# A change to a kernel

A Trainium2 kernel in Tile. Each change is traced through the code before it is run; then its result is given, and at the end why.

## The inputs

From the reference program:

~~~python
D_MODEL = 1024
BATCH = 1
SEQ = 2048
DEPTH = 1
MIX_WIDTH = D_MODEL
ATTN_WIDTH = MIX_WIDTH // 2
HEAD_DIM = 64
N_HEADS = ATTN_WIDTH // HEAD_DIM
SSM_WIDTH = MIX_WIDTH - ATTN_WIDTH
SSM_GROUP = 16
N_SSM_GROUPS = SSM_WIDTH // SSM_GROUP
STATE_DIM = 64
Q_BLOCK = 128
D_FF = ((8 * D_MODEL // 3 + 127) // 128) * 128
CONV_WIDTH = 3
IN_COLS = 3 * ATTN_WIDTH + N_HEADS + SSM_WIDTH
N_MOD = 6
EPS = 1e-6
NEG_INF = -1e30
kernel_name = "fox_s5_hymba_convffn_adaln"
_drawn_inputs = setup_inputs
def setup_inputs(seed: int = 0) -> dict:
    key = jax.random.key(seed)
    ks = jax.random.split(key, 26)
    f32 = jnp.float32
    nrm = lambda k, shp, s: jax.random.normal(k, shp, f32) * s
    L, D, G, P, C = DEPTH, D_MODEL, N_SSM_GROUPS, STATE_DIM, SSM_GROUP
    a_im_base = math.pi * jnp.arange(P, dtype=f32)
    return {
        "x": nrm(ks[0], (BATCH, SEQ, D), 1.0),
        "c": nrm(ks[1], (BATCH, D), 1.0),
        "w_ada": nrm(ks[2], (L, D, N_MOD * D), 0.5 * D ** -0.5),
        "b_ada": nrm(ks[3], (L, N_MOD * D), 0.02),
        "g_mix": 1.0 + nrm(ks[4], (L, D), 0.02),
        "w_in": nrm(ks[5], (L, D, IN_COLS), D ** -0.5),
        "b_fgate": 3.0 + nrm(ks[6], (L, N_HEADS), 0.5),
        "a_re": -0.5 + nrm(ks[7], (L, G, P), 0.01),
        "a_im": a_im_base + nrm(ks[8], (L, G, P), 0.01),
        "log_dt": jax.random.uniform(ks[9], (L, G), f32, math.log(1e-3), math.log(1e-1)),
        "ssm_b_re": nrm(ks[10], (L, G, P, C), (2 * C) ** -0.5),
        "ssm_b_im": nrm(ks[11], (L, G, P, C), (2 * C) ** -0.5),
        "ssm_c_re": nrm(ks[12], (L, G, C, P), (2 * P) ** -0.5),
        "ssm_c_im": nrm(ks[13], (L, G, C, P), (2 * P) ** -0.5),
        "d_skip": nrm(ks[14], (L, G, C), 1.0),
        "w_glu": nrm(ks[15], (L, G, C, C), C ** -0.5),
        "b_glu": nrm(ks[16], (L, G, C), 0.02),
        "g_attn_out": 1.0 + nrm(ks[17], (L, ATTN_WIDTH), 0.02),
        "g_ssm_out": 1.0 + nrm(ks[18], (L, SSM_WIDTH), 0.02),
        "w_out": nrm(ks[19], (L, MIX_WIDTH, D), MIX_WIDTH ** -0.5),
        "g_ffn": 1.0 + nrm(ks[20], (L, D), 0.02),
        "w_up": nrm(ks[21], (L, D, 2 * D_FF), D ** -0.5),
        "conv_w": nrm(ks[22], (L, CONV_WIDTH, D_FF), CONV_WIDTH ** -0.5),
        "conv_b": nrm(ks[23], (L, D_FF), 0.02),
        "w_down": nrm(ks[24], (L, D_FF, D), D_FF ** -0.5),
        "g_final": 1.0 + nrm(ks[25], (D,), 0.02),
    }
def setup_inputs(seed=0):
    import zlib
    import numpy as np
    out = dict(_drawn_inputs(seed))
    spreads = {}
    factors = {'g_mix': 8.0,
     'a_re': 64.0,
     'a_im': 27.464,
     'log_dt': 34.68,
     'ssm_b_re': 37.496,
     'ssm_b_im': 41.488,
     'ssm_c_re': 35.288,
     'ssm_c_im': 40.336,
     'b_glu': 8.0,
     'g_attn_out': 25.982,
     'g_ssm_out': 24.509,
     'g_ffn': 8.0,
     'conv_b': 23.362,
     'g_final': 7.878}
    for name, (base, spread) in spreads.items():
        noise = np.random.default_rng([zlib.crc32(name.encode()), seed]).standard_normal(out[name].shape)
        drawn = base * np.exp(spread * noise) if base else spread * noise
        out[name] = __import__('jax').numpy.asarray(drawn.astype(out[name].dtype))
    for name, factor in factors.items():
        out[name] = (out[name] * factor).astype(out[name].dtype)
    return out
~~~

## The kernel

This version passes the check below. Parts that the changes do not touch are left out, as marked.

~~~python
import itertools
import math
from contextlib import ExitStack, contextmanager
import numpy as np
import concourse.bass as bass
import concourse.tile as tile
from concourse import mybir
from concourse.masks import make_identity
from concourse._compat import with_exitstack
F32 = mybir.dt.float32
F32R = mybir.dt.float32r
BF16 = mybir.dt.bfloat16
# ... lines 13 to 16 left out
PSUM = bass.MemoryType.PSUM
DRAM = bass.MemoryType.DRAM
P = 128
S = 2048
D = 1024
KT = D // P
NB = 4
TB = S // NB
H = 8
NG = 32
NPAIR = NG // 2
DFF = 2816
# ... lines 29 to 35 left out
XB = 6
OPD = 0
RT = 1
# ... lines 39 to 56 left out
    for cc, (c0, n) in enumerate(((1024, 256), (1280, 256), (1536, 264), (1800, 256))):
# ... lines 58 to 60 left out
class Weights:
# ... lines 62 to 93 left out
    def get_kept(self, off, n):
# ... lines 95 to 104 left out
        self.nc.scalar.copy(hi[:, :n], raw[:, :n])
        return hi, lo
@with_exitstack
def hybrid_layer(ctx, tc, x, c_t, w_ada, b_col, gains, w_flat, bf_row, a_re, a_im, log_dt,
                 sb_re, sb_im, sc_re, sc_im, dskip, glu, bglu, conv, out):
    nc = tc.nc
    V, A, G, T, Q = nc.vector, nc.scalar, nc.gpsimd, nc.tensor, nc.sync
    const = ctx.enter_context(tc.tile_pool(name="const", bufs=1))
    wpool = ctx.enter_context(tc.tile_pool(name="w", bufs=2))
    small = ctx.enter_context(tc.tile_pool(name="small", bufs=4))
# ... lines 115 to 130 left out
    ones = const.tile([P, 1], F32, name="ones")
    G.memset(ones, 1.0)
# ... lines 133 to 146 left out
    bcol = const.tile([P, 48], F32, name="bcol")
    Q.dma_start(bcol, b_col)
    ct = const.tile([P, 8], F32, name="ct")
    Q.dma_start(ct, c_t)
    mod = {k: const.tile([P, 8], F32, name=f"mod_{k}") for k in ("gm", "sm", "tm", "gf", "sf", "tf")}
    ss_att = const.tile([P, 4 * NB], F32, name="ss_att")
    r_x = ct
# ... lines 154 to 164 left out
        V.tensor_scalar(out=i, in0=v.bitcast(I32), scalar1=1, scalar2=None, op0=ALU.logical_shift_right)
        V.tensor_scalar(out=i, in0=i, scalar1=-1.0, scalar2=RSQRT_MAGIC, op0=ALU.mult, op1=ALU.add)
# ... lines 167 to 175 left out
    sil = const.tile([P, 8], F32, name="sil")
    A.activation(sil, ct, AF.Tanh, scale=0.5)
    V.tensor_scalar(out=sil, in0=sil, scalar1=1.0, scalar2=0.5, op0=ALU.add, op1=ALU.mult)
    V.tensor_tensor(out=sil, in0=sil, in1=ct, op=ALU.mult)
    def dt(name, shape):
        return dram.tile(shape, F32, name=name)
    qb_d = [dt(f"qb{b}", [H // 2, 2, P, TB]) for b in range(NB)]
    kb_d = [dt(f"kb{b}", [H // 2, 2, P, TB]) for b in range(NB)]
    cum_d = dt("cum", [2, H, S])
    v_d = [dt(f"v{b}", [4, P, H, 2, 64]) for b in range(NB)]
    u_d = dt("u_d", [S, 512])
    att_d = [dt(f"att{b}", [4, P, TB]) for b in range(NB)]
    ssm_d = [dt(f"ssm{b}", [TB, 512]) for b in range(NB)]
# ... lines 189 to 194 stand in the diff
    vfu_slots, qk_slots, out_slots, up_slots, dn_slots = [], [], [], [], []
    for _, n, _, kn in _in_slots():
        vfu_slots.append((off, n * kn, n)); off += P * n * kn
    for _ in range(8):
        qk_slots.append((off, 1024)); off += P * 1024
    for _ in range(8):
        out_slots.append((off, 1024)); off += P * 1024
# ... lines 202 to 208 left out
    def opened(stack, name, **kw):
        return stack.enter_context(tc.tile_pool(name=name, reuse_waits="tile", **kw))
# ... lines 211 to 214 left out
    vq_psum = opened(vqp_ctx, "vq_ps", bufs=1, space=PSUM, side="right")
    in_ctx = ExitStack()
    qs_psum = in_ctx.enter_context(tc.tile_pool(name="qs_ps", bufs=1, space=PSUM))
    in_ps = in_ctx.enter_context(tc.tile_pool(name="in_ps", bufs=1, space=PSUM))
    xp = in_ctx.enter_context(tc.tile_pool(name="x", bufs=3))
    st = in_ctx.enter_context(tc.tile_pool(name="stage", bufs=2))
    def proj_ps():
        return in_ps.tile([P, 512], F32, name="proj_ps", tag="proj", bufs=4)
    def misc_ps():
        return in_ps.tile([P, 512], F32, name="misc_ps", tag="misc", bufs=1)
    def prep_ps():
        return in_ps.tile([P, 512], F32, name="prep_ps", tag="prep", bufs=1)
    def vq_ps():
        return vq_psum.tile([P, 512], F32, name="vq_ps", tag="vq", bufs=1)
    def pair_ps(pool):
        n = itertools.count()
        return lambda: vq_ps() if next(n) % 2 else pool.tile([P, 512], F32, name="qs_ps", tag="qs", bufs=1)
# ... lines 232 to 248 left out
    def ada_first(between):
        ps_fns = (vq_ps, lambda: qs_psum.tile([P, TB], F32, name="ada_ps", tag="qs", bufs=1))
        for hf in range(2):
            cols, js = slice(hf * TB, (hf + 1) * TB), slice(hf * 4, hf * 4 + 4)
            ps = ps_fns[hf]()
            for k in range(KT):
                nm = "h_lo" if hf == 0 else "h_hi"
                wt = hp.tile([P, TB], F32, name="wada", tag=nm, bufs=9)
# ... lines 257 to 270 stand in the diff
            wt = xp.tile([P, D], F32, name="wada", tag="xt", bufs=XB)
            Q.dma_start(wt, w_ada[sec, k])
            if k == 0:
                E.tensor_scalar(out=acc, in0=wt, scalar1=sil[:, 0:1], scalar2=None, op0=ALU.mult)
            else:
                E.scalar_tensor_tensor(out=acc, in0=wt, scalar=sil[:, k : k + 1], in1=acc, op0=ALU.mult, op1=ALU.add)
        return acc
    def ada_col(acc, ps_fn, sec, dst, j0=0, n=8):
        ps = ps_fn()
        for j in range(n):
            T.matmul(ps[:, j : j + 1], lhsT=acc[:, j * P : (j + 1) * P], rhs=ones[:, 0:1], start=True, stop=True)
        c0 = sec * 8 + j0
        V.tensor_tensor(out=dst, in0=ps[:, 0:n], in1=bcol[:, c0 : c0 + n], op=ALU.add)
    def fold_gain(dst, g0):
        V.scalar_tensor_tensor(out=dst, in0=dst, scalar=1.0, in1=gain[:, g0 : g0 + 8], op0=ALU.add, op1=ALU.mult)
    sq_pool = [xp]
    def sum_squares(acc, first, src, cols, eng, tmp=None):
        if first:
            A.activation(acc[:, cols], src, AF.Square)
        else:
            sq = sq_pool[-1].tile([P, TB], F32, name="sq", tag="sq", bufs=2)[:, cols] if tmp is None else tmp
            A.activation(sq, src, AF.Square)
            eng.tensor_tensor(out=acc[:, cols], in0=acc[:, cols], in1=sq, op=ALU.add)
    def sq_acc():
        return sq_pool[-1].tile([P, TB], F32, name="sq_acc", tag="sq_acc", bufs=2)
    def token_sums(ps, acc, s0, n):
        for i in range(n):
            T.matmul(ps[:, i : i + 1], lhsT=acc[:, (s0 + i) * P : (s0 + i + 1) * P], rhs=ones[:, 0:1],
                     start=True, stop=True)
    def over_channels(ps, r, n):
        for i in range(n):
            T.transpose(ps[:, i * P : (i + 1) * P], r[:, i : i + 1].broadcast_to([P, P]), ident)
    def norm_sums(acc, ps_fn, late=False):
        ps = ps_fn()
        token_sums(ps, acc, 0, 4)
        return rsqrt_mean(ps[:, 0:4], 4, D, late)
    def norm_factor(acc, ps_fn, direct=False, late=False):
        return spread(norm_sums(acc, ps_fn, late), ps_fn, direct)
    def spread(r, ps_fn, direct=False):
        ps = ps_fn()
        over_channels(ps, r, 4)
        if direct:
            return ps
        rt = sq_pool[-1].tile([P, TB], F32, name="rt", tag="rt", bufs=RT)
        A.copy(rt, ps)
        return rt
    def h_parts():
        return [hp.tile([P, TB], F32R, name=f"h_{nm}", tag=f"h_{nm}", bufs=9) for nm in ("hi", "lo")]
    def split_h(f, shift=None, parts=None):
        hi, lo = parts or h_parts()
        if shift is None:
            A.copy(hi, f)
            V.tensor_tensor(out=lo, in0=f, in1=hi.bitcast(F32), op=ALU.subtract)
        else:
            A.activation(hi, f, AF.Identity, bias=shift)
            V.scalar_tensor_tensor(out=lo, in0=f, scalar=shift, in1=hi.bitcast(F32), op0=ALU.add, op1=ALU.subtract)
# ... lines 327 to 329 left out
    def modulate(rows, rt, scale, shift, keep=None):
        res = []
        for k in range(KT):
            f = h_f()
            V.scalar_tensor_tensor(out=f, in0=rows[k // 2][:, k % 2], scalar=scale[:, k : k + 1], in1=rt,
                                   op0=ALU.mult, op1=ALU.mult)
            if keep is not None:
                Q.dma_start(keep[k], f)
            res.append(split_h(f, shift[:, k : k + 1]))
        return res
    def load_x(b):
        rows, acc = [], sq_acc()
        for j in range(4):
            xt = xp.tile([P, 2, TB], F32, name="xt", tag="xt", bufs=XB)
            Q.dma_start(xt, x[b, j])
# ... lines 345 to 354 stand in the diff
        for k in range(KT):
            hi, lo = h_parts()
            f, sc = rows[k // 2][:, k % 2], mod["gm"][:, k : k + 1]
            A.activation(hi, f, AF.Copy, scale=sc)
            V.scalar_tensor_tensor(out=lo, in0=f, scalar=sc, in1=hi.bitcast(F32), op0=ALU.mult, op1=ALU.subtract)
            res.append((hi, lo))
        return res
    sm_hl = [st.tile([P, 8], F32R, name=f"sm_{nm}", bufs=1) for nm in ("hi", "lo")]
    bf2 = st.tile([P, H], F32, name="bf2", bufs=1)
    cmask = st.tile([P, 16], F32, name="cmask", bufs=1)
    V.reduce_max(out=cmask, in_=ident.rearrange("k (r c) -> k c r", r=8), axis=AX.X)
    def u_shifts(wu):
        A.copy(sm_hl[0], mod["sm"])
        V.tensor_tensor(out=sm_hl[1], in0=mod["sm"], in1=sm_hl[0].bitcast(F32), op=ALU.subtract)
        for cc in (2, 3):
# ... lines 370 to 372 left out
            for k in range(KT):
                wh, wl = (t[:, (k % 4) * n : (k % 4 + 1) * n] for t in sl[k // 4])
                lh, ll = (t[:, k : k + 1].broadcast_to([P, P]) for t in sm_hl)
                for j, (lt, rt) in enumerate(((lh, wh), (lh, wl), (ll, wh))):
                    T.matmul(ps[:, 0:n], lhsT=lt, rhs=rt, start=(k == 0 and j == 0), stop=(k == KT - 1 and j == 2))
            c0 = 8 if cc == 2 else 0
            if cc == 2:
                V.tensor_tensor(out=bf2, in0=ps[:, 0:8], in1=bf, op=ALU.add)
            t = st.tile([P, 256], F32, name="ust", tag="ust").rearrange("p (g c) -> p g c", c=16)
            V.tensor_tensor(out=t, in0=ps[:, c0 : c0 + 256].rearrange("p (g c) -> p g c", c=16),
                            in1=cmask.unsqueeze(1).broadcast_to([P, 16, 16]), op=ALU.mult)
# ... lines 384 to 392 left out
    def token_rows(pss, h, s0, sl, n):
        for k in range(KT):
            hi, lo = h[k]
            wh, wl = sl[k // 4]
            c0 = (k % 4) * n
            for i, ps in enumerate(pss):
                ts = slice((s0 + i) * P, (s0 + i + 1) * P)
                lh, ll = hi[:, ts], lo[:, ts]
                for j, (lt, rt) in enumerate(((lh, wh), (lh, wl), (ll, wh))):
# ... lines 402 to 408 stand in the diff
            pss = [proj_ps() for _ in range(4)] if (b, cc) in ((2, 2),) else [None] * 4
            if pss[0] is not None:
                token_rows(pss, h, 0, sl, n)
            for s, ps in enumerate(pss):
                if ps is None:
                    ps = proj_ps()
# ... lines 415 to 424 stand in the diff
                copy(ust, ps[:, c0 : c0 + 256])
                t0 = b * TB + s * P
                Q.dma_start(u_d[t0 : t0 + P, (cc - 2) * 256 : (cc - 1) * 256], ust)
        return h
    def proj_qkv(b, h, vq_ps, hook=None, each=iter(())):
        def qk(ms):
            ws = [weights.get(*qk_slots[m]) for m in ms]
            pss = [vq_ps() for _ in ms]
            for k in range(KT):
                hi, lo = h[k]
                for (wh, wl), ps in zip(ws, pss):
                    a, bb = wh[:, k * P : (k + 1) * P], wl[:, k * P : (k + 1) * P]
                    for i, (lt, rt) in enumerate(((a, hi), (a, lo), (bb, hi))):
                        mark[0] = T.matmul(ps, lhsT=lt, rhs=rt, start=(k == 0 and i == 0), stop=(k == KT - 1 and i == 2))
            for m, ps in zip(ms, pss):
# ... lines 440 to 442 left out
                A.activation(hi, ps, AF.Copy, scale=sc)
# ... lines 444 to 454 left out
        for cc in range(2):
            sl = [weights.get(*vfu_slots[cc * 2 + kh][:2]) for kh in range(2)]
            for s in range(4):
                ps = vq_ps()
# ... lines 459 to 461 left out
                A.copy(vst[:, :, 0, :], pv)
# ... lines 463 to 473 left out
        V.tensor_scalar(out=xx, in0=src, scalar1=88.0, scalar2=-170.0, op0=ALU.min, op1=ALU.max)
        V.tensor_scalar(out=n, in0=xx, scalar1=LOG2E, scalar2=MAGIC, op0=ALU.mult, op1=ALU.add)
        V.tensor_scalar(out=n, in0=n, scalar1=MAGIC, scalar2=None, op0=ALU.subtract)
        V.scalar_tensor_tensor(out=r, in0=n, scalar=-LN2_HI, in1=xx, op0=ALU.mult, op1=ALU.add)
        V.scalar_tensor_tensor(out=r, in0=n, scalar=-LN2_LO, in1=r, op0=ALU.mult, op1=ALU.add)
        cs = [1.0 / 5040, 1.0 / 720, 1.0 / 120, 1.0 / 24, 1.0 / 6, 0.5, 1.0]
        V.tensor_scalar(out=p, in0=r, scalar1=cs[0], scalar2=cs[1], op0=ALU.mult, op1=ALU.add)
# ... lines 481 to 483 left out
        V.tensor_tensor(out=p, in0=p, in1=r, op=ALU.mult)
        V.tensor_scalar(out=p, in0=p, scalar1=1.0, scalar2=None, op0=ALU.add)
        V.tensor_scalar(out=e, in0=n, scalar1=0.5, scalar2=MAGIC, op0=ALU.mult, op1=ALU.add)
        V.tensor_scalar(out=e, in0=e, scalar1=MAGIC, scalar2=None, op0=ALU.subtract)
        V.tensor_tensor(out=n, in0=n, in1=e, op=ALU.subtract)
# ... lines 489 to 494 left out
    bf = const.tile([P, H], F32, name="bf")
    Q.dma_start(bf, bf_row)
    f_all = st.tile([P, 16, H], F32, name="f_all", bufs=1)
    def forget():
        shp = [P, P]
        slots = [t[:, i * P : (i + 1) * P] for t in (xp.tile([P, D], F32, name="fg", tag="xt", bufs=XB) for _ in range(2))
                 for i in range(8)]
        def tl(nm, d=F32):
            return slots.pop().bitcast(d) if d != F32 else slots.pop()
        off_m = tl("off_m")
        G.memset(off_m, 1.0)
        ov = off_m.rearrange("p (h t) -> p h t", h=H)
        G.affine_select(out=ov, in_=ov, pattern=[[-16, H], [0, 16]], compare_op=ALU.is_ge, fill=0.0, base=0,
                        channel_multiplier=1)
# ... lines 509 to 517 stand in the diff
        V.reciprocal(out=q, in_=q)
        V.tensor_tensor(out=q, in0=q, in1=e, op=ALU.mult)
        V.tensor_tensor(out=s2, in0=q, in1=q, op=ALU.mult)
        V.tensor_scalar(out=y, in0=s2, scalar1=1.0 / 17, scalar2=1.0 / 15, op0=ALU.mult, op1=ALU.add)
        for m in (13, 11, 9, 7, 5, 3, 1):
            V.tensor_tensor(out=y, in0=y, in1=s2, op=ALU.mult)
            V.tensor_scalar(out=y, in0=y, scalar1=1.0 / m, scalar2=None, op0=ALU.add)
        V.scalar_tensor_tensor(out=y, in0=y, scalar=-2.0, in1=q, op0=ALU.mult, op1=ALU.mult)
        V.scalar_tensor_tensor(out=y, in0=z, scalar=0.0, in1=y, op0=ALU.min, op1=ALU.add)
        ps = misc_ps()
# ... lines 528 to 530 left out
        V.tensor_tensor_scan(out=cum, data0=ones.broadcast_to([P, P]), data1=lf, initial=0.0, op0=ALU.mult, op1=ALU.add)
        ps2 = misc_ps()
# ... lines 533 to 535 left out
        V.tensor_scalar(out=cum, in0=cum, scalar1=offs, scalar2=-1.0, op0=ALU.add, op1=ALU.mult)
        chi, clo = tl("hi", F32R), tl("lo", F32R)
        V.tensor_copy(chi, cum)
        V.tensor_tensor(out=clo, in0=cum, in1=chi.bitcast(F32), op=ALU.subtract)
# ... lines 540 to 545 left out
        V.tensor_scalar(out=n, in0=w, scalar1=2.0 / math.pi, scalar2=MAGIC, op0=ALU.mult, op1=ALU.add)
        V.tensor_scalar(out=n, in0=n, scalar1=MAGIC, scalar2=None, op0=ALU.subtract)
# ... lines 548 to 555 left out
        V.tensor_scalar(out=r, in0=r, scalar1=0.8, scalar2=-0.8, op0=ALU.min, op1=ALU.max)
        V.tensor_tensor(out=r2, in0=r, in1=r, op=ALU.mult)
        V.tensor_scalar(out=sp, in0=r2, scalar1=1.0 / 362880, scalar2=-1.0 / 5040, op0=ALU.mult, op1=ALU.add)
# ... lines 559 to 561 left out
        V.tensor_tensor(out=sp, in0=sp, in1=r, op=ALU.mult)
        V.tensor_scalar(out=cp, in0=r2, scalar1=-1.0 / 3628800, scalar2=1.0 / 40320, op0=ALU.mult, op1=ALU.add)
# ... lines 564 to 566 left out
        V.tensor_scalar(out=q, in0=n, scalar1=0.25, scalar2=MAGIC, op0=ALU.mult, op1=ALU.add)
        V.tensor_scalar(out=q, in0=q, scalar1=MAGIC, scalar2=-4.0, op0=ALU.subtract, op1=ALU.mult)
        V.tensor_tensor(out=q, in0=q, in1=n, op=ALU.add)
        V.tensor_scalar(out=q, in0=q, scalar1=2.0, scalar2=-2.0, op0=ALU.min, op1=ALU.max)
        V.scalar_tensor_tensor(out=t, in0=q, scalar=-1.0, in1=q, op0=ALU.mult, op1=ALU.max)
        V.tensor_scalar(out=n, in0=t, scalar1=-1.0, scalar2=2.0, op0=ALU.mult, op1=ALU.add)
        V.tensor_tensor(out=q, in0=q, in1=n, op=ALU.mult)
        V.tensor_scalar(out=t, in0=t, scalar1=-1.0, scalar2=1.0, op0=ALU.mult, op1=ALU.add)
        V.tensor_tensor(out=sn, in0=q, in1=cp, op=ALU.mult)
        V.tensor_tensor(out=n, in0=t, in1=sp, op=ALU.mult)
        V.tensor_tensor(out=sn, in0=sn, in1=n, op=ALU.add)
        V.tensor_tensor(out=cn, in0=t, in1=cp, op=ALU.mult)
        V.tensor_tensor(out=n, in0=q, in1=sp, op=ALU.mult)
        V.tensor_tensor(out=cn, in0=cn, in1=n, op=ALU.subtract)
# ... lines 581 to 588 left out
    def ssm_tables(pp):
        misc_ps = prep_ps
# ... lines 591 to 607 left out
        V.tensor_tensor(out=zr, in0=ar, in1=dtt, op=ALU.mult)
        V.tensor_tensor(out=zi, in0=ai, in1=dtt, op=ALU.mult)
# ... lines 610 to 616 left out
        V.tensor_tensor(out=lr[:, 1, :], in0=e1, in1=wc, op=ALU.mult)
        V.tensor_tensor(out=li[:, 1, :], in0=e1, in1=ws, op=ALU.mult)
        for m in (1, 2, 4):
            fr = lr[:, m : m + 1, :].broadcast_to([P, m, NPAIR])
            fi = li[:, m : m + 1, :].broadcast_to([P, m, NPAIR])
            cmul(V, lr[:, m + 1 : 2 * m + 1, :], li[:, m + 1 : 2 * m + 1, :], lr[:, 1 : m + 1, :], li[:, 1 : m + 1, :],
                 fr, fi, t8[:, 0:m, :])
        V.tensor_tensor(out=r8, in0=e1, in1=e1, op=ALU.mult)
        V.tensor_tensor(out=r8, in0=r8, in1=r8, op=ALU.mult)
        V.tensor_tensor(out=r8, in0=r8, in1=r8, op=ALU.mult)
        nr, den, fr, fi = tl("nr"), tl("den"), tl("fr"), tl("fi")
        V.tensor_scalar(out=nr, in0=lr[:, 1, :], scalar1=1.0, scalar2=None, op0=ALU.subtract)
        ni = li[:, 1, :]
        V.tensor_tensor(out=den, in0=ar, in1=ar, op=ALU.mult)
        V.tensor_tensor(out=t4, in0=ai, in1=ai, op=ALU.mult)
        V.tensor_tensor(out=den, in0=den, in1=t4, op=ALU.add)
        V.reciprocal(out=den, in_=den)
        V.tensor_tensor(out=fr, in0=nr, in1=ar, op=ALU.mult)
        V.tensor_tensor(out=t4, in0=ni, in1=ai, op=ALU.mult)
        V.tensor_tensor(out=fr, in0=fr, in1=t4, op=ALU.add)
        V.tensor_tensor(out=fr, in0=fr, in1=den, op=ALU.mult)
        V.tensor_tensor(out=fi, in0=ni, in1=ar, op=ALU.mult)
        V.tensor_tensor(out=t4, in0=nr, in1=ai, op=ALU.mult)
        V.tensor_tensor(out=fi, in0=fi, in1=t4, op=ALU.subtract)
        V.tensor_tensor(out=fi, in0=fi, in1=den, op=ALU.mult)
# ... lines 642 to 661 left out
        for j in range(8):
            A.copy(lrr[:, j, :], lr[:, 7 - j, :])
            A.copy(lir[:, j, :], li[:, 7 - j, :])
# ... lines 665 to 667 left out
        for i0, tr_, ti_ in ((3, pl_re, pl_im), (7, ph_re, ph_im)):
            G.memset(tr_[:, :, 0:1], 1.0)
            G.memset(ti_[:, :, 0:1], 0.0)
            for i in range(4):
                m = 1 << i
                shp = [P, NPAIR, m]
                cmul(V, tr_[:, :, m : 2 * m], ti_[:, :, m : 2 * m], tr_[:, :, 0:m], ti_[:, :, 0:m],
                     wr[i + i0].unsqueeze(2).broadcast_to(shp), wi[i + i0].unsqueeze(2).broadcast_to(shp), pt8[:, :, 0:m])
        def batches(marks):
# ... lines 677 to 679 left out
            for q in range(4):
                with tc.issue_after(marks[q].ins):
                    qs = slice(4 * q, 4 * q + 4)
                    td = tab_d[q].rearrange("q p n -> p q n")
                    def powers(t, n):
                        return t.rearrange("p m q -> p q m")[:, qs, :].unsqueeze(3).broadcast_to([P, 4, n, 16])
                    def coef(t, n):
                        return t[:, qs, :].unsqueeze(2).broadcast_to([P, 4, n, 16])
                    rt = tl("rt", [P, 2, 16, 16])
# ... lines 689 to 692 left out
                    cmul(V, e_re, e_im, coef(bbr, 8), coef(bbi, 8), powers(lrr, 8), powers(lir, 8),
                         rt.rearrange("p q a b -> p (q a b)").rearrange("p (q m c) -> p q m c", q=4, m=8))
                    for r0 in range(0, 4, 2):
# ... lines 696 to 698 left out
                        hr_, hi_, lr_, li_ = (t[:, ps_, :].unsqueeze(d).broadcast_to(shp)
                                              for t, d in ((ph_re, 3), (ph_im, 3), (pl_re, 2), (pl_im, 2)))
                        cmul(V, c_t_, s_t_, hr_, hi_, lr_, li_, rt)
                        G.dma_start(td[:, r0 : r0 + 2, 256:512], c_t_.rearrange("p q a b -> p q (a b)"))
                        G.dma_start(td[:, r0 : r0 + 2, 512:768], s_t_.rearrange("p q a b -> p q (a b)"))
                    for half in range(2):
                        ps = misc_ps()
# ... lines 706 to 713 left out
                        V.tensor_tensor(out=dg, in0=ident[0:16, 0:16].unsqueeze(1).broadcast_to([16, 4, 16]),
                                        in1=dsq.unsqueeze(2).broadcast_to([16, 4, 16]), op=ALU.mult)
# ... lines 716 to 719 left out
                    for pr in range(4):
                        wb = tl("wb", [P, 2 * P])
                        ps = misc_ps()
                        for a, e in enumerate((e_re, e_im)):
                            T.transpose(ps[:, a * P : (a + 1) * P], e[:, pr].rearrange("p j c -> p (j c)"), ident)
                        A.copy(wb, ps[:, 0 : 2 * P])
                        Q.dma_start(td[:, pr, 0:256], wb)
                    for a, f in enumerate((f_re, f_im)):
                        c0 = 768 + a * P
                        Q.dma_start(td[:, :, c0 : c0 + P], f[:, :, 1:9, :].rearrange("p q m c -> p q (m c)"))
        return batches
    def ssm(sp, sps):
        hb = sp.tile([P, NG], F32, name="hb", bufs=1)
        Q.dma_start(hb, bglu)
        V.tensor_scalar(out=hb, in0=hb, scalar1=0.5, scalar2=None, op0=ALU.mult)
# ... lines 735 to 737 left out
        def stage_a(p, vin):
# ... lines 739 to 750 left out
            csb = cs.unsqueeze(1).broadcast_to([P, 2, 256])
            snb = sn.unsqueeze(1).broadcast_to([P, 2, 256])
            ps = sps.tile([P, 512], F32, name="in_ps", tag="in", bufs=1)
            c0 = (p % 4) * 32
            for kb in range(2):
                uc = sp.tile([P, 2, 8, 16], F32, name="uc", tag="uc")
                A.copy(uc, vin[kb][:, :, c0 : c0 + 32].rearrange("k j (g c) -> k g j c", g=2))
                for g in range(2):
# ... lines 759 to 767 stand in the diff
                for g in range(2):
                    T.matmul(ss[g * 64 : (g + 1) * 64, a * 256 : (a + 1) * 256], lhsT=wb[:, a, g * 64 : (g + 1) * 64],
                             rhs=ug[:, g, :], start=True, stop=True)
            sv = ss.rearrange("p (a k) -> p a k", a=2)
            m1 = sp.tile([P, 2, 256], F32, name="m1", tag="m1")
            m2 = sp.tile([P, 2, 256], F32, name="m2", tag="m2")
            V.tensor_tensor(out=m1, in0=sv, in1=csb, op=ALU.mult)
# ... lines 775 to 778 left out
            for a in range(2):
                V.tensor_tensor_scan(out=gg[:, a], data0=r8[:, p : p + 1].broadcast_to([P, 256]), data1=m1[:, a],
# ... lines 781 to 787 left out
            return ft, ttg, glt, ug, hs
        def stage_b(p, vout, ft, ttg, glt, ug, hs):
            yp = sps.tile([P, 512], F32, name="y_ps", tag="y", bufs=1)
            for g in range(2):
                yo = yp[:, g * 256 : (g + 1) * 256]
                T.matmul(yo, lhsT=ttg[:, g, :], rhs=ug[:, g, :], start=True, stop=False)
# ... lines 794 to 796 left out
            A.activation(y2, yp, AF.Square, scale=math.sqrt(0.044715))
            V.scalar_tensor_tensor(out=y2, in0=y2, scalar=1.0, in1=yp, op0=ALU.add, op1=ALU.mult)
            A.activation(y2, y2, AF.Tanh, scale=math.sqrt(2.0 / math.pi))
# ... lines 800 to 806 left out
            for g in range(2):
                A.activation(th[:, g * 256 : (g + 1) * 256], gp[:, g * 256 : (g + 1) * 256], AF.Tanh, scale=0.25,
# ... lines 809 to 811 left out
            c0 = (p % 4) * 32
# ... lines 813 to 817 left out
            for kb in range(2):
                A.activation(vout[kb][:, :, c0 : c0 + 32].rearrange("k t (g c) -> k g t c", g=2),
                             pt[:, kb * 256 : (kb + 1) * 256].rearrange("k (g t c) -> k g t c", g=2, t=8), AF.Copy, scale=0.25)
        vin = vout = None
        pend = None
        for p in range(NPAIR + 1):
# ... lines 824 to 833 left out
            if pend is not None:
# ... lines 835 to 838 left out
                if pp_ % 4 == 3:
                    cols = slice((pp_ // 4) * P, (pp_ // 4 + 1) * P)
                    for kb in range(2):
                        for hf in range(2):
                            dst = ssm_d[kb * 2 + hf][:, cols].rearrange("(k j) c -> k j c", j=8)
                            Q.dma_start(dst, vout[kb][hf * 64 : (hf + 1) * 64])
# ... lines 845 to 847 left out
    def att_max(b, h):
# ... lines 849 to 861 left out
        def part(ch, s):
# ... lines 863 to 867 left out
            to = mx[:, s, ch : ch + 1]
            if ch == b:
                sc = ps[:, 0 : (s + 1) * P]
                V.tensor_tensor_reduce(out=sc, in0=sc, in1=mask_q[:, (3 - s) * P :], scale=1.0, scalar=3.0 * NEG,
                                       op0=ALU.add, op1=ALU.max, accum_out=to)
            else:
                V.reduce_max(out=to, in_=ps[:, 0:n], axis=AX.X)
# ... lines 875 to 898 left out
    def att_main(b, h, qa, qb, ka):
        o_ps = att_ps.tile([P, 512], F32, name="o_ps", tag="o", bufs=1)
        acc = [att_pool.tile([P, TB], F32, name=f"acc{j}", tag=f"acc{j}", bufs=1) for j in range(2 if b else 1)]
        state = {"first": True, "held": None, "kb": None, "vt": None, "acc": [False, False]}
        def part(ch, i):
# ... lines 904 to 911 left out
            c0 = min(i * P, 256) if ch == b else 0
# ... lines 913 to 925 left out
            if e0 > c0:
                G.memset(pf[:, c0:e0], 0.0)
            A.activation(pf[:, e0:], ps[:, e0:], AF.Exp)
            A.copy(ph[:, cs], pf[:, cs])
# ... lines 930 to 933 left out
            if not state["acc"][j]:
                eng.tensor_copy(acc[j], pf)
                state["acc"][j] = True
            else:
                eng.tensor_tensor(out=acc[j][:, cs], in0=acc[j][:, cs], in1=pf[:, cs], op=ALU.add)
# ... lines 939 to 945 left out
        def fin():
# ... lines 947 to 955 left out
            A.copy(at[mine], o_ps[other])
            V.tensor_tensor(out=at[mine], in0=o_ps[mine], in1=at[mine], op=ALU.add)
            if b > 0:
                V.tensor_tensor(out=acc[0], in0=acc[0], in1=acc[1], op=ALU.add)
            A.copy(sums[mine], acc[0][other])
            V.tensor_tensor(out=sums[mine], in0=sums[mine], in1=acc[0][mine], op=ALU.add)
# ... lines 962 to 969 left out
            A.copy(rx.rearrange("p (a n) -> p a n", n=64), rd.unsqueeze(2).broadcast_to([P, 8, 64]))
# ... lines 971 to 979 left out
            if h == H - 1:
# ... lines 981 to 989 left out
    def attention(blocks, lead=0):
        heads = [(b, h) for b in blocks for h in range(H)]
# ... lines 992 to 1005 left out
    def ada_late(sec, key):
        late_acc.append((ada_acc(sec, V), sec, key))
    def ada_cols():
        with tc.issue_after(mark[0].ins):
            while late_acc:
                acc, sec, key = late_acc.pop(0)
                ada_col(acc, prep_ps, sec, mod[key])
    def ada_mid(pool, sec, key):
        for hf in range(2):
            acc = pool.tile([P, TB], F32, name="ada_mid", tag="ka2", bufs=1)
            for k in range(KT):
                wt = att_pool.tile([P, TB], F32, name="wada", tag=f"ka{3 + k % 2}", bufs=1)
                Q.dma_start(wt, w_ada[sec, k, :, hf * TB : (hf + 1) * TB])
                sc = sil[:, k : k + 1]
                if k == 0:
                    V.tensor_scalar(out=acc, in0=wt, scalar1=sc, scalar2=None, op0=ALU.mult)
                else:
                    V.scalar_tensor_tensor(out=acc, in0=wt, scalar=sc, in1=acc, op0=ALU.mult, op1=ALU.add)
                if k == KT - 1:
                    ada_col(acc, max_ps, sec, mod[key][:, hf * 4 : hf * 4 + 4], hf * 4, 4)
                yield
    ap_ = in_ctx.enter_context(tc.tile_pool(name="ada", bufs=1))
    with tc.tile_pool(name="prep", bufs=1) as pp, tc.tile_pool(name="wu", bufs=1) as wup:
        wu = []
        def between(hf):
            if hf == 0:
                wu.extend(load_u_weights(wup, vfu_slots[4:5]))
                wu.append(load_x(2))
            else:
                wu.extend(load_u_weights(wup, vfu_slots[5:6]))
        ada_first(between)
        rows0 = wu.pop(1)
        batches = ssm_tables(pp)
# ... lines 1039 to 1050 stand in the diff
        proj_qkv(1, h, pair_ps(qs_psum))
        ada_late(4, "gf")
        h = proj_u(0, rows0, wu)
        ada_late(3, "sf")
        forget()
        ada_cols()
        fold_gain(mod["gf"], 8)
        ada_late(2, "tm")
    proj_qkv(0, h, pair_ps(qs_psum), ada_cols)
# ... lines 1060 to 1071 left out
    qs_ps = pair_ps(qs_last_ps)
    def qs_last():
        return qs_last_ps.tile([P, 512], F32, name="qs_ps", tag="qs", bufs=1)
# ... lines 1075 to 1079 left out
    def row(tag="row"):
        return row_pool[tag].tile([P, 2, TB], F32, name="row", tag="row", bufs=4)
# ... lines 1082 to 1085 left out
    def mix_t(b, tag="row", late_parts=None, ps_fn=None):
# ... lines 1087 to 1095 left out
        rows, ss = [], small.tile([P, 8], F32, name="ss")
        for s in range(4):
            t = row(tag)
# ... lines 1099 to 1102 left out
            rows.append(t)
        res = {}
        rs = rsqrt_mean(ss[:, 0:4], 4, 512)
        for s in range(4):
            f = rows[s][:, 1]
            V.tensor_scalar(out=f, in0=f, scalar1=rs[:, s : s + 1], scalar2=None, op0=ALU.mult)
        for k in range(4):
            ps = ps_fn()
            for s in range(4):
                T.transpose(ps[:, s * P : (s + 1) * P], rows[s][:, 1, k * P : (k + 1) * P], ident)
            f = scratch()
            A.activation(f, ps, AF.Copy, scale=gain[:, 20 + k : 21 + k])
            res[4 + k] = split_h(f, parts=parts(4 + k))
        ra = spread(rsqrt_mean(ss_att[:, 4 * b : 4 * b + 4], 4, 512), ps_fn)
        for k in range(4):
            f = rows[k][:, 0]
# ... lines 1119 to 1121 left out
    def out_proj(b, mt, tag="row", hooks={}):
        xs, acc = [], sq_acc()
        for j in range(4):
            t = row(tag)
            Q.dma_start(t, x[b, j])
            xs.append(t)
        for d in range(8):
# ... lines 1129 to 1131 left out
            for k in (4, 5, 6, 7, 0, 1, 2, 3):
                hi, lo = mt[k]
                a, bb = wh[:, k * P : (k + 1) * P], wl[:, k * P : (k + 1) * P]
                for lt, rt in ((a, hi), (a, lo), (bb, hi)):
                    mark[0] = T.matmul(ps, lhsT=lt, rhs=rt, start=(i == 0), stop=(i == 23))
                    i += 1
            f = xs[d // 2][:, d % 2]
            V.scalar_tensor_tensor(out=f, in0=ps, scalar=mod["tm"][:, d : d + 1], in1=f, op0=ALU.mult, op1=ALU.add)
            if b in x1_d:
                Q.dma_start(x1_d[b][d], f)
            sum_squares(acc, d == 0, f, slice(0, TB), V)
# ... lines 1143 to 1145 left out
        return xs, acc
    def h2_of(b, xs, acc):
        ps_fn = ff_ps if b == 0 else op_ps
        return modulate(xs, norm_factor(acc, ps_fn, True, b == 0), mod["gf"], mod["sf"])
    def up(h2, i):
        pss = []
        for br in range(2):
# ... lines 1153 to 1155 left out
            for k in range(KT):
                hi, lo = h2[k]
                a, bb = wh[:, k * P : (k + 1) * P], wl[:, k * P : (k + 1) * P]
                for lt, rt in ((a, hi), (a, lo), (bb, hi)):
                    filler(ps, lt, rt, n, 23)
# ... lines 1161 to 1168 left out
        V.scalar_tensor_tensor(out=t, in0=gs[:, 1 : TB + 1], scalar=cv[:, i, 1:2], in1=t, op0=ALU.mult, op1=ALU.add)
        V.scalar_tensor_tensor(out=t, in0=gs[:, 2 : TB + 2], scalar=cv[:, i, 2:3], in1=t, op0=ALU.mult, op1=ALU.add)
# ... lines 1171 to 1198 left out
    def finish(b, sq):
        rt = norm_factor(sq, op_ps, late=b == 1)
# ... lines 1201 to 1213 left out
    def up_rows(f1, one):
# ... lines 1215 to 1219 left out
        f2, t1 = [], []
# ... lines 1221 to 1236 left out
    def up_pair(i, ops, ups):
# ... lines 1238 to 1325 left out
        t1 = comb(b12, b11, c13[:, 0])
# ... lines 1327 to 1332 left out
    def down_both(ap, rp, dps, misc):
# ... lines 1334 to 1337 left out
        def w_cols(f0, n, d):
            raw = wpool.tile([P, WSLOT], F32, name="w_raw", tag="w_raw", bufs=2)
            o, c0 = 0, 0
# ... lines 1341 to 1493 left out
        for b in (2, 3):
# ... lines 1495 to 1510 left out
            else:
# ... lines 1512 to 1528 left out
                rows = ap.tile([P, 6 * P], F32, name="rows", tag="s12", bufs=2)
                with tc.high_priority():
                    for p in range(2):
                        finish_last(3, y[3], r[p], p, rows, misc, bank)
    def norm_of(b, yt, sq, misc):
        ps = misc()
        token_sums(ps, sq, 0, 4)
        r = rsqrt_mean(ps[:, 0:4], 4, D, True)
        rt = spread(r, misc, True)
        rb = []
        def norm(ds):
            if not rb:
                rb.append(sq_pool[-1].tile([P, TB], F32, name="rt", tag="rt", bufs=RT))
                A.copy(rb[0], rt)
            for d in ds:
                if d in (1, 3, 5):
                    A.activation(yt[d], yt[d], AF.Copy, scale=gain[:, 24 + d : 25 + d])
                    G.tensor_tensor(out=yt[d], in0=yt[d], in1=rb[0], op=ALU.mult)
                else:
                    V.scalar_tensor_tensor(out=yt[d], in0=yt[d], scalar=gain[:, 24 + d : 25 + d], in1=rt,
# ... lines 1549 to 1552 left out
    def last_factor(yt, sq, p, ps_fn):
# ... lines 1554 to 1557 left out
        for t in (sq, end):
            for i in range(2):
                c = (2 * p + i) * P
                T.matmul(ps[:, i : i + 1], lhsT=t[:, c : c + P], rhs=ones[:, 0:1], start=(t is sq and i == 0),
                         stop=(t is end), skip_group_check=True)
        return rsqrt_mean(ps[:, 0:2], 2, D, True)
    def finish_last(b, yt, r, p, rows, ps_fn, bank):
        ts = slice(p * 256, (p + 1) * 256)
        rt = ra = ps_fn()[:, 0:256]
        over_channels(rt, r, 2)
# ... lines 1568 to 1570 left out
        rb = rows[:, ts]
        rb_copy = A.copy(rb, ra)
        for d in (1, 0, 3, 2, 5, 4, 7, 6):
            o = yt[d][:, ts]
            if d in (0, 2, 4):
                A.activation(o, o, AF.Copy, scale=gain[:, 24 + d : 25 + d])
                G.tensor_tensor(out=o, in0=o, in1=rb, op=ALU.mult)
            else:
                with ExitStack() as late:
                    if d > 5:
                        late.enter_context(tc.issue_after(root_of[0][0].ins))
                    V.scalar_tensor_tensor(out=o, in0=o, scalar=gain[:, 24 + d : 25 + d], in1=rt,
# ... lines 1583 to 1585 left out
    with tc.tile_pool(name="ssm", bufs=2) as sp, tc.tile_pool(name="ssm_ps", bufs=1, space=PSUM) as sps:
# ... lines 1587 to 1592 left out
    fps = opened(ff_ctx, "ffn_ps", bufs=2, space=PSUM)
    row_pool = {"row": opened(rp_ctx, "rows", bufs=4)}
    fp = opened(fp_ctx, "ffn", bufs=2)
    actp = opened(act_ctx, "act", bufs=6)
    sq_pool.append(fp)
    with tc.high_priority():
        mt = mix_t(0)
# ... lines 1600 to 1610 stand in the diff
    sc_extra += [qs_last, vq_ps]
    with tc.high_priority():
        x1, sq1 = out_proj(0, mt)
        yt += [y_tile(d, F32) for d in range(8)]
        h2 = h2_of(0, x1, sq1)
    attention((1, 2, 3), LEAD)
    att_ctx.close()
# ... lines 1618 to 1625 left out
    def block2(step):
        if step == 0:
            ops["r2"] = norm_sums(ops["sq2"], op_ps, True)
        else:
            one = h_rows(ops["x2"], spread(ops["r2"], op_ps, True))
            ops["f1"] = [one(k) for k in range(8)]
    def block3():
        steps = up_rows(ops["f1"], h_rows(xb, spread(ops["r3"], op_ps, True)))
        rows = next(steps)
        for nm in ("b11", "b21"):
            ops[nm] = [split_h(f) for f in rows[nm]]
        next(steps)
        ops["t1"] = [split_h(f, parts=late_pair(late, 14)) for f in rows["t1"]]
        next(steps)
        spare = [f("hh", [P, TB + 2 * (f is vq_a)], F32R)[:, 0:TB] for f in (vq_b, vq_c, vq_a) for _ in range(2)]
        ops["t2"] = [split_h(f, parts=late_pair(late, 14) if k < 3 else spare[0:2]) for k, f in enumerate(rows["t2"])]
        next(steps)
        ops["b22"] = [split_h(rows["b22"][k], parts=spare[2 + 2 * k : 4 + 2 * k] if k < 2 else None) for k in range(3)]
        return steps, rows
    for b in range(2):
        i = 0
        for g, n in enumerate(FFG):
# ... lines 1648 to 1657 left out
            for d in range(8):
# ... lines 1659 to 1667 left out
                if last and d == OPD:
                    with behind():
                        r = norm_sums(sq1 if b == 0 else sqb, op_ps, b == 1)
                if last and d == OPD + 1:
                    with behind():
                        if b == 0:
                            h2 = modulate(x1n, spread(r, op_ps, True), mod["gf"], mod["sf"])
                        else:
                            ops["r3"] = r
                            steps, rows = block3()
# ... lines 1678 to 1686 left out
    with tc.high_priority():
        ops["b22"].append(split_h(rows["b22"][3], parts=late_pair(up, 6)))
# ... lines 1689 to 1691 left out
        ops["t3"] = [split_h(f, parts=new()) for f, new in zip(rows["t3"], free)]
        next(steps)
        ops["t4"] = [split_h(f, parts=[part(fp, 1, f"yt{2 * k + j}") for j in range(2)]) for k, f in enumerate(rows["t4"])]
# ... lines 1695 to 1708 left out
    with ExitStack() as stk:
# ... lines 1710 to 1713 left out
        def misc():
            return dps.tile([P, 512], F32, name="misc_ps", tag="misc", bufs=2)
        down_both(ap, rp, dps, misc)
    hp_ctx.close()
def _layout(inp):
# ... lines 1719 to 1737 left out
    for i in range(NFF):
        for br in range(2):
            c0 = br * DFF + i * P
# ... lines 1741 to 1785 left out
~~~

## The check

Each version is built for the chip and then run in the instruction-level simulator with its race detector on. The run must end, and the outputs must be finite and agree with the reference within bounds. A version can fail by a data race, a semaphore race, a deadlock, NaN or inf, wrong values, a read of memory that it has not written, or a refusal by the build. The simulator fills memory that was never written with NaN and refuses most reads of bytes that still belong to an earlier tile. Tile gives a tile its slot at its first write; tiles of one tag take their slots in the order in which the code first writes them, while other ready work may be reordered; a deadlock over slots is found when the kernel is built.

## Change 1, to the kernel above

~~~diff
--- before.py
+++ after.py
@@ -189,6 +189,7 @@
     tab_d = [dt(f"tab{q}", [4, P, 1024]) for q in range(4)]
     tt_d = [dt(f"tt{q}", [8, P, P]) for q in range(4)]
     x1_d = {b: [dt(f"x1_{b}_{d}", [P, TB]) for d in range(8)] for b in (2, 3)}
+    f_d = dt("f3", [KT, P, TB])
     act_d = {i: dt(f"act{i}", [2, P, 2, TB]) for i in FIRST + LAST}
     op_d = {j: {k: dt(f"op{j}{k}", [P, 2, TB]) for k in KINDS} for js in JOINT for j in js}
     off = 0
@@ -257,14 +258,27 @@
                 Q.dma_start(wt, w_ada[1, k, :, cols])
                 T.matmul(ps[0:1, :], lhsT=sil[:, k : k + 1], rhs=wt, start=(k == 0), stop=(k == KT - 1))
             between(hf)
-            row = ap_.tile([P, D], F32, name="ada_acc", tag="ada_acc", bufs=2)[:, 0:TB]
-            A.copy(row[0:1, :], ps[0:1, :])
-            pc = prep_ps()
-            for j in range(4):
-                T.matmul(pc[:, j : j + 1], lhsT=row[0:1, j * P : (j + 1) * P], rhs=ones[0:1, 0:1], start=True, stop=True)
             gm = mod["gm"][:, js]
-            V.tensor_tensor(out=gm, in0=pc[:, 0:4], in1=bcol[:, 8 + hf * 4 : 12 + hf * 4], op=ALU.add)
+            ada_row(ps, 1, hf, gm)
             V.scalar_tensor_tensor(out=gm, in0=gm, scalar=1.0, in1=gain[:, js], op0=ALU.add, op1=ALU.mult)
+    def ada_row(ps, sec, hf, to):
+        row = ap_.tile([P, D], F32, name="ada_acc", tag="ada_acc", bufs=2)[:, 0:TB]
+        A.copy(row[0:1, :], ps[0:1, :])
+        pc = prep_ps()
+        for j in range(4):
+            T.matmul(pc[:, j : j + 1], lhsT=row[0:1, j * P : (j + 1) * P], rhs=ones[0:1, 0:1], start=True, stop=True)
+        c0 = sec * 8 + hf * 4
+        V.tensor_tensor(out=to, in0=pc[:, 0:4], in1=bcol[:, c0 : c0 + 4], op=ALU.add)
+    def ada_shift():
+        pss = [vq_ps(), qs_psum.tile([P, TB], F32, name="ada_ps", tag="qs", bufs=1)]
+        for k in range(KT):
+            wt = xp.tile([P, D], F32, name="wada", tag="xt", bufs=XB)
+            Q.dma_start(wt, w_ada[0, k])
+            for hf in range(2):
+                T.matmul(pss[hf][0:1, :], lhsT=sil[:, k : k + 1], rhs=wt[:, hf * TB : (hf + 1) * TB], start=(k == 0),
+                         stop=(k == KT - 1))
+        for hf in range(2):
+            ada_row(pss[hf], 0, hf, mod["sm"][:, hf * 4 : hf * 4 + 4])
     def ada_acc(sec, E):
         acc = ap_.tile([P, D], F32, name="ada_acc", tag="ada_acc", bufs=2)
         for k in range(KT):
@@ -345,10 +359,9 @@
             rows.append(xt)
             for a in range(2):
                 sum_squares(acc, j == 0 and a == 0, xt[:, a], slice(0, TB), V)
-        if b < 2:
+        if b != 2:
             return rows, norm_factor(acc, misc_ps)
-        r = norm_sums(acc, misc_ps)
-        V.tensor_copy(r_x[:, (b - 2) * 4 : (b - 1) * 4], r)
+        V.tensor_copy(r_x[:, 0:4], norm_sums(acc, misc_ps))
         return rows, None
     def scaled(rows):
         res = []
@@ -402,7 +415,7 @@
                     mark[0] = T.matmul(ps[:, 0:n], lhsT=lt, rhs=rt[:, c0 : c0 + n], start=(k == 0 and j == 0),
                              stop=(k == KT - 1 and j == 2))
     def proj_u(b, rows, wu):
-        h = modulate(*rows, mod["gm"], mod["sm"]) if b < 2 else scaled(rows[0])
+        h = modulate(*rows, mod["gm"], mod["sm"], f_d if b == 3 else None) if b != 2 else scaled(rows[0])
         for cc in (2, 3):
             n = vfu_slots[cc * 2][2]
             sl = wu[(cc - 2) * 2 : (cc - 2) * 2 + 2]
@@ -415,10 +428,10 @@
                     token_rows([ps], h, s, sl, n)
                 c0 = 8 if cc == 2 else 0
                 def copy(o, i):
-                    if b < 2:
+                    if b != 2:
                         A.copy(o, i)
                     else:
-                        A.activation(o, i, AF.Copy, scale=r_x[:, (b - 2) * 4 + s : (b - 2) * 4 + s + 1])
+                        A.activation(o, i, AF.Copy, scale=r_x[:, s : s + 1])
                 if cc == 2:
                     copy(f_all[:, b * 4 + s, :], ps[:, 0:8])
                 ust = st.tile([P, 256], F32, name="ust", tag="ust")
@@ -509,9 +522,9 @@
         G.affine_select(out=off_m, in_=off_m, pattern=[[1, P]], compare_op=ALU.is_ge, fill=0.0, base=-1,
                         channel_multiplier=-1)
         z, az, q, s2, y = tl("z"), tl("az"), tl("q"), tl("s2"), tl("y")
-        for t0, shift in ((0, bf), (8, bf2)):
-            V.tensor_tensor(out=z.rearrange("p (h t) -> p t h", h=H)[:, t0 : t0 + 8], in0=f_all[:, t0 : t0 + 8],
-                            in1=shift.unsqueeze(1).broadcast_to([P, 8, H]), op=ALU.add)
+        for t0, t1, shift in ((0, 8, bf), (8, 12, bf2), (12, 16, bf)):
+            V.tensor_tensor(out=z.rearrange("p (h t) -> p t h", h=H)[:, t0:t1], in0=f_all[:, t0:t1],
+                            in1=shift.unsqueeze(1).broadcast_to([P, t1 - t0, H]), op=ALU.add)
         V.scalar_tensor_tensor(out=az, in0=z, scalar=-1.0, in1=z, op0=ALU.mult, op1=ALU.min)
         e = exp_acc(None, az, shp, "fx", tl)
         V.tensor_scalar(out=q, in0=e, scalar1=2.0, scalar2=None, op0=ALU.add)
@@ -759,9 +772,9 @@
                     T.transpose(ps[:, g * 256 + kb * P : g * 256 + (kb + 1) * P],
                                 uc[:, g].rearrange("k j c -> k (j c)"), ident)
             ug = sp.tile([P, 2, 256], F32, name="ug", tag="ug")
-            A.copy(ug[:, :, 0:P], ps.rearrange("p (g k) -> p g k", g=2)[:, :, 0:P])
+            A.copy(ug.rearrange("p g k -> p (g k)"), ps)
             for g in range(2):
-                A.activation(ug[:, g, P:], ps[:, g * 256 + P : (g + 1) * 256], AF.Identity,
+                A.activation(ug[:, g, P : P + 64], ug[:, g, P : P + 64], AF.Identity,
                              bias=u_shift[:, 2 * p + g : 2 * p + g + 1])
             ss = sps.tile([P, 512], F32, name="ss_ps", tag="in", bufs=1)
             for a in range(2):
@@ -1039,12 +1052,10 @@
         wu += load_u_weights(wup, vfu_slots[6:8])
         marks = []
         for b in (2, 3, 1):
-            if b == 1:
-                ada_cols()
             h = proj_u(b, rows0 if b == 2 else load_x(b), wu)
             marks.append(mark[0])
             if b == 2:
-                ada_late(0, "sm")
+                ada_shift()
         u_shifts(wu)
         batches(marks + marks[-1:])
         rows0 = load_x(0)
@@ -1600,11 +1611,12 @@
     mid = itertools.chain(*(ada_mid(att_pool, sec, key) for sec, key in ((5, 'tf'),)))
     for b in (2, 3):
         h = []
-        rt = spread(r_x[:, (b - 2) * 4 : (b - 1) * 4], qs_ps, True)
+        rt = spread(r_x[:, 0:4], qs_ps, True) if b == 2 else None
         for k in range(KT):
             f = h_f()
-            Q.dma_start(f, x[b, k // 2][:, k % 2])
-            V.scalar_tensor_tensor(out=f, in0=f, scalar=mod["gm"][:, k : k + 1], in1=rt, op0=ALU.mult, op1=ALU.mult)
+            Q.dma_start(f, x[b, k // 2][:, k % 2] if b == 2 else f_d[k])
+            if b == 2:
+                V.scalar_tensor_tensor(out=f, in0=f, scalar=mod["gm"][:, k : k + 1], in1=rt, op0=ALU.mult, op1=ALU.mult)
             h.append(split_h(f, mod["sm"][:, k : k + 1]))
         proj_qkv(b, h, qs_ps, each=mid)
     ka_t.append(itertools.cycle(ka_all + aug_tiles(att_pool, "ka", 3, 2) + aug_tiles(fp, "kx", 1)))
~~~

### Trace

1. The hunks, in diff order.
 - A DRAM tile `f_d` [8,128,512] F32 is added.
 - `ada_first` has its tail moved into `ada_row`. `ada_shift` is added and uses tags vq and qs (PSUM, bufs 1), xt (6), ada_acc (2) and prep (1).
 - `load_x` now takes the `norm_factor` path for b = 0, 1, 3; only block 2 writes `r_x[:, 0:4]`.
 - `proj_u` modulates b = 3, with `keep=f_d`.
 - The inner `copy` scales only for b = 2, by `r_x[:, s]`.
 - `forget` shifts in three ranges: 0-8, 8-12, 12-16.
 - `ug` is copied whole, then columns 128-191 are shifted in place.
 - The driver loses `ada_cols()` at b == 1, and `ada_late(0, "sm")` becomes `ada_shift()`.
 - The late q/k/v loop reads block 3 from `f_d`.

2. `ada_row` for the gain. Before: `bcol[:, 8 + hf * 4 : 12 + hf * 4]`. Now `c0 = sec * 8 + hf * 4` with sec = 1 gives 8 and 12, with width 4: the same columns. `to=gm` is `mod["gm"][:, js]`, and the gain fold still follows. `ada_row` is defined after `ada_first` in the text, but `ada_first(between)` is called in the driver near the end, when both names are bound. Identical arithmetic.

3. `ada_shift` operands. `wt` is [128,1024], filled by `Q.dma_start(wt, w_ada[0, k])`, the same form as `ada_acc` uses with sec. lhsT `sil[:, k:k+1]` is [128,1] and rhs is 512 columns, so the output is [1,512] F32: one bank, 2 KiB. For k = 0 both halves start; k = 3 accumulates; k = 7 stops. Do the two interleaved groups clear each other's bits? The Trainium skill's PSUM page says a start clears a bank × quadrant. Here `pss[0]` is the vq tile and `pss[1]` the qs tile, in different pools and so different banks. No clash.

4. The row step for sec 0: `A.copy(row[0:1, :], ps[0:1, :])` reads only partition 0, which is the one written. The four K = 1 matmuls into `pc[:, j]` each start and stop, and nothing accumulates across them, so clearing bits for earlier columns leaves their data. The add reads `pc[:, 0:4]`, all written on 128 partitions. Bias columns are 0-3 and 4-7, and the targets are `mod["sm"][:, 0:4]` and `[:, 4:8]`. All eight columns are filled, as `ada_col` did with sec 0. The sum over D is now wholly on the PE in F32 instead of partly on VectorE, the method `gm` already uses.

5. Who reads `mod["sm"]` first? Driver order: `proj_u(2)` takes `scaled`, with no shift; then `ada_shift()`; then `proj_u(3)` with `modulate(..., mod["sm"], ...)`. The write precedes the read in code, so Tile orders it. `u_shifts(wu)` comes later still. The removed `ada_cols()` would have drained only the sm entry. The list `late_acc` next receives gf and sf, then `ada_cols()` after `forget()`, then tm with the hook. Nothing remains unread.

6. Slots: can this close a cycle? Tag xt has 6: `load_x(2)` holds 4 until `scaled(2)` and its sums of squares. `wada` k = 0, 1 take two; k = 2 takes a slot when rows or a `wada` are released. All eight are freed by their matmuls, none held longer. Then `load_x(3)` takes four. The matmuls need vq and qs, last held by `ada_first`, whose readers are done on their own. `pc` needs prep, held before by the printed `ada_first` tiles; the `batches` that sit behind `marks` are written later, so their prep tiles come after `pc`. Tag ada_acc: two from `ada_first`, two from here, each freed after its four matmuls; then gf and sf. No holder waits on a later tile.

7. `load_x(3)` now calls `norm_factor`, which allocates `rt` with RT = 1 and misc twice. The misc tile of `norm_sums` is read by `rsqrt_mean` before `spread` asks for the next. `rt` for block 3 is freed by the eight `scalar_tensor_tensor` in `modulate`, and `load_x(1)` is called after `proj_u(3)`, so its `rt` follows. Tags h_hi and h_lo have 9 slots: block 3 needs 8 pairs, released by block 2's matmuls as before. The body of `h_f` is left out; its tile serves the same call for b = 1.

8. `r_x` is `ct`. Does `load_x(2)` overwrite `ct` before `sil` reads it? The `sil` lines come far earlier, and the write stays in columns 0-3. The printed readers are the `copy` closure (b = 2 only, `s` 0-3) and the late loop with `[:, 0:4]`. The printed lines hold no reader of columns 4-7 any more.

9. The store `Q.dma_start(keep[k], f)`. Argument order: `modulate(rows, rt, scale, shift, keep=None)` receives `*rows` as (rows, rt), then gm, sm, f_d. `keep[k]` is [128,512], matching f. The value is x·gm·rt, before the shift, since `split_h` does not write f. The late loop loads `f_d[k]` for k = 0..7, skips the multiply, and `split_h(f, mod["sm"][:, k])` adds the shift. So block 3's h equals the one used for u. The Trainium skill's DMA page says two DMAs on one queue are unordered without a completion wait. Does anything order store and load? `f_d` is a Tile DRAM tile like `x1_d`, written in code before it is read, so Tile's tracked dependency supplies that wait. DMA on SP touches SBUF and DRAM only.

10. `proj_u` outputs: block 3's `f_all` rows 12-15 now include sm·W for the gate columns, so they want only `bf`. `forget` gives (12,16,bf); (8,12,bf2) covers block 2. Broadcast shapes are [P, 8, H], [P, 4, H] and [P, 4, H], matching `f_all` slices. Rows 0-15 all filled.

11. `ug`: the transposes place g, kb at `g * 256 + kb * P`, so flat (g k) equals `ps`. kb = 1 covers tokens 1024-2047, 8 per k; columns 128-191 are tokens 1024-1535, block 2, and 192-255 are block 3. The shift hits `P : P + 64` only, as it should. For p = 0, g = 1 the columns are 384-447 flat. Does the in-place Identity read stale copy output? Both run on ScalarE, and Tile tracks the read-after-write on `ug`; the matmuls read `ug` after both. F32 in SBUF is legal, and both transposes for both g have filled all 512 columns of `ps`.

12. The late loop's `qs_ps` is an alternator. Formerly `spread` called it once for each b, now only for b = 2, so block 3's parity flips. The two slots have bufs 1 and alternate, so successive calls still get different banks, and block 2's `rt` is freed after eight V operations. `rt = None` for b = 3 is never used, because the multiply is under `if b == 2`. Only parity moves.

13. Weighing: no printed line yields a fault. The riskiest new access is block 3's early modulate with `mod["sm"]` plus the reload from `f_d`; it is closed by `ada_shift()` standing before `proj_u(3)` and by `Q.dma_start(keep[k], f)` on a tracked DRAM tile. The residual doubt is slot order around xt, prep and the unseen `h_f`. The forecast is a pass.

Verdict before the run: it passes the check (chance of passing: 88 in 100).

### Result

The version passed the check.

## Why change 1 passed

A near version read memory that it had not written, or went out of bounds:

~~~text
RuntimeError: Attempt to read data for sbuf tensor mod_sm_98 (id: 17) accessed memory that's uninitialized
~~~

From that version to this one:

~~~diff
--- before.py
+++ after.py
@@ -259,12 +259,25 @@
                 T.matmul(ps[0:1, :], lhsT=sil[:, k : k + 1], rhs=wt, start=(k == 0), stop=(k == KT - 1))
             between(hf)
-            row = ap_.tile([P, D], F32, name="ada_acc", tag="ada_acc", bufs=2)[:, 0:TB]
-            A.copy(row[0:1, :], ps[0:1, :])
-            pc = prep_ps()
-            for j in range(4):
-                T.matmul(pc[:, j : j + 1], lhsT=row[0:1, j * P : (j + 1) * P], rhs=ones[0:1, 0:1], start=True, stop=True)
             gm = mod["gm"][:, js]
-            V.tensor_tensor(out=gm, in0=pc[:, 0:4], in1=bcol[:, 8 + hf * 4 : 12 + hf * 4], op=ALU.add)
+            ada_row(ps, 1, hf, gm)
             V.scalar_tensor_tensor(out=gm, in0=gm, scalar=1.0, in1=gain[:, js], op0=ALU.add, op1=ALU.mult)
+    def ada_row(ps, sec, hf, to):
+        row = ap_.tile([P, D], F32, name="ada_acc", tag="ada_acc", bufs=2)[:, 0:TB]
+        A.copy(row[0:1, :], ps[0:1, :])
+        pc = prep_ps()
+        for j in range(4):
+            T.matmul(pc[:, j : j + 1], lhsT=row[0:1, j * P : (j + 1) * P], rhs=ones[0:1, 0:1], start=True, stop=True)
+        c0 = sec * 8 + hf * 4
+        V.tensor_tensor(out=to, in0=pc[:, 0:4], in1=bcol[:, c0 : c0 + 4], op=ALU.add)
+    def ada_shift():
+        pss = [vq_ps(), qs_psum.tile([P, TB], F32, name="ada_ps", tag="qs", bufs=1)]
+        for k in range(KT):
+            wt = xp.tile([P, D], F32, name="wada", tag="xt", bufs=XB)
+            Q.dma_start(wt, w_ada[0, k])
+            for hf in range(2):
+                T.matmul(pss[hf][0:1, :], lhsT=sil[:, k : k + 1], rhs=wt[:, hf * TB : (hf + 1) * TB], start=(k == 0),
+                         stop=(k == KT - 1))
+        for hf in range(2):
+            ada_row(pss[hf], 0, hf, mod["sm"][:, hf * 4 : hf * 4 + 4])
     def ada_acc(sec, E):
         acc = ap_.tile([P, D], F32, name="ada_acc", tag="ada_acc", bufs=2)
@@ -1040,10 +1053,8 @@
         marks = []
         for b in (2, 3, 1):
-            if b == 1:
-                ada_cols()
             h = proj_u(b, rows0 if b == 2 else load_x(b), wu)
             marks.append(mark[0])
             if b == 2:
-                ada_late(0, "sm")
+                ada_shift()
         u_shifts(wu)
         batches(marks + marks[-1:])
~~~

The place most easily broken is block 3's early modulation: `modulate(*rows, mod["gm"], mod["sm"], f_d if b == 3 else None)` now reads `mod["sm"]` in the second trip of `for b in (2, 3, 1)`. What keeps it right is `ada_shift()`, written under `if b == 2:`, which fills `mod["sm"][:, hf * 4 : hf * 4 + 4]` for both halves before `proj_u(3)` is written.

In the near version `ada_late(0, "sm")` only appended an accumulator to `late_acc`. The write of `mod["sm"]` happens in `ada_col`, reached through `ada_cols()` under `if b == 1:`, one trip after block 3's read. The message names `mod_sm_98` as uninitialized. It does not name the reader; likely it is `A.activation(hi, f, AF.Identity, bias=shift)` in `split_h`.

In the kernel before the change the same two lines were safe, because blocks 2 and 3 both went through `scaled`, which reads only `mod["gm"]`; the first `modulate` was block 1's, after `ada_cols()`.

The deciding rule is code order: Tile orders a read after writes already traced, and cannot wait for a write that the code issues later. It follows from the code and the message. On a chip that read would take whatever SBUF held (not run).

The trace in hindsight. Step 5 decided it: it sets the read in `proj_u(3)` against the write in `ada_shift()`, the order the near version's message shows broken. The recounts hold: bias columns 8 to 15 and 0 to 7, block 2 in columns 128 to 191 of each `ug` half, eight slices of the one `f_d` tile. Steps 6 and 7 leaned on left-out code, the rest of `ssm_tables` and the body of `h_f`; the result settles, for the build and simulator, that no slot cycle arises there. It also settles for the simulator the `f_d` store and reload of step 9 and the changed bank alternation of step 12.

To carry over. When a change moves a block onto an earlier path that reads a late-computed vector, find the instruction that actually writes that vector, not the call that queues it, and check that the code writes it before the new first read.
